# A change to a kernel

A Trainium2 kernel in Tile. Each change is traced through the code before it is run; then its result is given, and at the end why.

## The inputs

From the reference program:

~~~python
D_MODEL = 1024
BATCH = 1
SEQ = 256
DEPTH = 2
N_MIXERS = 2
SB_HEADS = 16
SB_HEAD_DIM = D_MODEL // SB_HEADS
Q_BLOCK = 128
D_RNN = (D_MODEL * 5) // 4
LRU_BLOCKS = 10
LRU_BLOCK_W = D_RNN // LRU_BLOCKS
CONV_W = 4
LRU_C = 8.0
D_FF = ((8 * D_MODEL // 3 + 127) // 128) * 128
N_SUB = 3
MACARON_W = 0.5
EPS = 1e-6
N_SB_LAYERS = (DEPTH + 1) // 2
N_LRU_LAYERS = DEPTH // 2
kernel_name = "hybrid_stickbreak_rglru_macaron_adaln"
_drawn_inputs = setup_inputs
def setup_inputs(seed: int = 0) -> dict:
    key = jax.random.key(seed)
    ks = jax.random.split(key, 24)
    D = D_MODEL
    f32 = jnp.float32
    nrm = lambda k, shape, s: jax.random.normal(k, shape, f32) * s
    x = nrm(ks[0], (BATCH, SEQ, D), 1.0)
    c = nrm(ks[1], (BATCH, D), 1.0)
    mod_w = nrm(ks[2], (DEPTH, D, N_SUB * 3 * D), 0.2 * D ** -0.5)
    mod_b = nrm(ks[3], (DEPTH, N_SUB * 3 * D), 0.05)
    norm_g = 1.0 + nrm(ks[4], (DEPTH, N_SUB, D), 0.02)
    ffn_w_gu = nrm(ks[5], (DEPTH, 2, D, 2 * D_FF), D ** -0.5)
    ffn_w_down = nrm(ks[6], (DEPTH, 2, D_FF, D), D_FF ** -0.5)
    sb_w_qkv = nrm(ks[7], (N_SB_LAYERS, D, 3 * D), D ** -0.5)
    sb_w_o = nrm(ks[8], (N_SB_LAYERS, D, D), D ** -0.5)
    lru_w_in = nrm(ks[9], (N_LRU_LAYERS, D, 2 * D_RNN), D ** -0.5)
    lru_conv_w = nrm(ks[10], (N_LRU_LAYERS, CONV_W, D_RNN), CONV_W ** -0.5)
    lru_conv_b = nrm(ks[11], (N_LRU_LAYERS, D_RNN), 0.02)
    lru_w_r = nrm(ks[12], (N_LRU_LAYERS, LRU_BLOCKS, LRU_BLOCK_W, LRU_BLOCK_W), LRU_BLOCK_W ** -0.5)
    lru_b_r = nrm(ks[13], (N_LRU_LAYERS, D_RNN), 0.1)
    lru_w_i = nrm(ks[14], (N_LRU_LAYERS, LRU_BLOCKS, LRU_BLOCK_W, LRU_BLOCK_W), LRU_BLOCK_W ** -0.5)
    lru_b_i = nrm(ks[15], (N_LRU_LAYERS, D_RNN), 0.1)
    a_c = jax.random.uniform(ks[16], (N_LRU_LAYERS, D_RNN), f32, 0.9, 0.999)
    a0 = a_c ** (1.0 / LRU_C)
    lru_lambda = jnp.log(a0) - jnp.log1p(-a0)
    lru_w_out = nrm(ks[17], (N_LRU_LAYERS, D_RNN, D), D_RNN ** -0.5)
    final_norm_g = 1.0 + nrm(ks[18], (D,), 0.02)
    return {"x": x, "c": c, "mod_w": mod_w, "mod_b": mod_b, "norm_g": norm_g,
            "ffn_w_gu": ffn_w_gu, "ffn_w_down": ffn_w_down,
            "sb_w_qkv": sb_w_qkv, "sb_w_o": sb_w_o,
            "lru_w_in": lru_w_in, "lru_conv_w": lru_conv_w, "lru_conv_b": lru_conv_b,
            "lru_w_r": lru_w_r, "lru_b_r": lru_b_r, "lru_w_i": lru_w_i, "lru_b_i": lru_b_i,
            "lru_lambda": lru_lambda, "lru_w_out": lru_w_out, "final_norm_g": final_norm_g}
def setup_inputs(seed=0):
    import zlib
    import numpy as np
    out = dict(_drawn_inputs(seed))
    spreads = {}
    factors = {'lru_b_r': 8.0, 'lru_b_i': 3.405, 'final_norm_g': 2.909}
    for name, (base, spread) in spreads.items():
        noise = np.random.default_rng([zlib.crc32(name.encode()), seed]).standard_normal(out[name].shape)
        drawn = base * np.exp(spread * noise) if base else spread * noise
        out[name] = __import__('jax').numpy.asarray(drawn.astype(out[name].dtype))
    for name, factor in factors.items():
        out[name] = (out[name] * factor).astype(out[name].dtype)
    return out
~~~

## The kernel

This version passes the check below. Parts that the changes do not touch are left out, as marked.

~~~python
from contextlib import ExitStack
import concourse.bass as bass
import concourse.tile as tile
from concourse import mybir
from concourse._compat import with_exitstack
F32 = mybir.dt.float32
F32R = mybir.dt.float32r
BF16 = mybir.dt.bfloat16
AF = mybir.ActivationFunctionType
ALU = mybir.AluOpType
PSUM = bass.MemoryType.PSUM
P = 128
T = 256
TX = T + 2
D = 1024
KD = D // P
DFF = 2816
NF = DFF // P
DR = 1280
NR = DR // P
NB = NR // 2
S = 384
# ... lines 23 to 26 left out
CH = 2048
HALF = 1024
SQ = 8
# ... lines 30 to 35 left out
AHEAD = {(1, 0): 3}
# ... lines 37 to 44 left out
OFF_BR = OFF_CB + NR
# ... lines 46 to 58 left out
CELL = P
LOOK, MARGIN = 6, 500.0
class Space:
    def __init__(self, name, cells, view, prev=()):
        self.name, self.cells, self.view, self.prev = name, cells, view, prev
        self.queue, self.head, self.live = [], 0, 0
# ... lines 65 to 67 left out
    def fit(self, n):
        best = None
        for a in range(self.cells - n + 1):
            part = self.free[a : a + n]
# ... lines 72 to 79 left out
class Buf:
    def __init__(self, space=None, n=1, ap=None, name=""):
        self.space, self.n, self.fixed, self.name = space, n, ap, name
        self.at, self.uses, self.hist, self.all, self.users = None, 0, {}, [], []
    def __call__(self):
        return self.fixed if self.fixed is not None else self.space.view(self.at, self.n)
# ... lines 86 to 97 left out
class Program:
    def __init__(self):
        self.ops, self.loads = [], {}
        self.pe = 0.0
    def op(self, eng, cost, fn, r=(), w=(), after=(), table=None, lat=None):
        o = Op()
        o.eng, o.cost, o.fn, o.table, o.lat = eng, cost, fn, table, lat
# ... lines 105 to 110 left out
        for acc, write in ((r, False), (w, True)):
            for b in acc:
                b, part = b if isinstance(b, tuple) else (b, None)
# ... lines 114 to 153 left out
    def schedule(self):
        ops = self.ops
# ... lines 156 to 190 left out
        table = None
# ... lines 192 to 195 left out
        head = {e: 0 for e in queue}
# ... lines 197 to 246 left out
        while len(order) < len(ops):
# ... lines 248 to 283 left out
            t, _, o = best
            cand[o.eng].remove(o)
            if o.eng == "ACT":
                if t - busy >= TABLE_NS and (gap is None or t - busy > gap[0]):
                    gap = (t - busy, o)
                if o.table is not None:
                    if o.table != table:
# ... lines 291 to 293 left out
                        table = o.table
# ... lines 295 to 326 left out
def c_act(n, psum=False, ptr=0):
# ... lines 328 to 330 left out
def c_mm(n, passes=3):
    return (432.0 if passes == 4 else 114.0 * passes) * max(n, 256) / 256
def c_dma(n, rate=RATE):
    return n * P * 4 / rate + 20.0
@with_exitstack
def trunk(ctx, tc, xT, cb, par, modw, gu0, gu, wdn, qk, wv, wo, win, wri, wout, out):
# ... lines 337 to 339 left out
    pr = Program()
    const = ctx.enter_context(tc.tile_pool(name="const", bufs=1))
    psum = ctx.enter_context(tc.tile_pool(name="ps", bufs=1, space=PSUM))
    def f32(ap):
        return ap.bitcast(F32)
    def ring(name, n, cols, dt=F32, pl=const, pitch=0):
        if pitch:
            whole = pl.tile([P, n * pitch], dt, tag=name, name=name)
# ... lines 348 to 351 left out
    banks, _ = ring("bank", 8, 512, pl=psum)
    banks.exclusive = True
    rawr, _ = ring("raw", 3, CH)
    modr, _ = ring("rawm", 4, D)
    def weights(name, odd):
        space, tiles = ring(name, 7, HALF + 32, F32R)
# ... lines 358 to 364 left out
    hxr, _ = ring("hx", 20, TX, F32R, pitch=320)
    const.tile([P, HKPAD], F32, tag="pad2", name="pad2")
    hkr, _ = ring("hk", 2, T, F32R)
    sqr, _ = ring("sq", 2, T)
    ssqr, _ = ring("ssq", 2, T)
    rmsr, _ = ring("rms", 1, T)
    rstr, _ = ring("rst", 1, T)
    hpr, _ = ring("hpre", 3, T)
    bcr, _ = ring("bc", 4, 2)
    tr, _ = ring("tr", 2, T)
    sgr, _ = ring("sg", 3, T)
    ar, at = ring("a", 3, T)
    xbr, xbt = ring("xb", 2, T + 4)
    phase = {"tiles": None, "stack": None, "now": -1}
    phases = []
    def new_phase(r_cells, f_cells, dts=(F32R, F32)):
        k = len(phases)
        prev = phases[-1]["spaces"] if phases else ()
        ph = {"size": (r_cells, f_cells), "dts": dts}
        def view(which):
            def v(at, n):
                enter(k)
                return phase["tiles"][which][:, at * CELL : (at + n) * CELL]
            return v
        ph["spaces"] = tuple(
            Space(f"ph{k}{n}", c, view(i), prev) for i, (n, c) in enumerate((("r", r_cells), ("f", f_cells))))
        phases.append(ph)
        return ph["spaces"]
    def enter(k):
# ... lines 394 to 399 left out
        pl = st.enter_context(tc.tile_pool(name=f"ph{k}", bufs=1, reuse_waits="tile"))
        tiles = []
        for n, c, dt in zip("rf", phases[k]["size"], phases[k]["dts"]):
            tiles.append(pl.tile([P, c * CELL], dt, name=f"arena{n}{k}") if c else None)
        phase.update(tiles=tiles, stack=st, now=k)
    def fixed(name, cols, dt=F32):
# ... lines 406 to 419 left out
    ntri = fixed("ntri", P, F32R)
    dve.tensor_copy(ntri, t32[:, :P])
    none_ = fixed("none", P, F32R)
    dve.tensor_copy(none_, t32[:, P:])
    ident = fixed("ident", P, BF16)
    mask = fixed("mask", T, BF16)
    pool.affine_select(at[1][:, :P], ones, [[1, P]], ALU.is_equal, 0.0, base=0, channel_multiplier=-1)
    dve.tensor_copy(ident, at[1][:, :P])
    pool.memset(at[2], 0.0)
    for o in (0, P):
        pool.affine_select(at[2][:, o : o + P], at[2][:, o : o + P], [[1, P]], ALU.is_gt, NEG,
                           base=0, channel_multiplier=-1)
    dve.tensor_copy(mask, at[2])
# ... lines 433 to 448 left out
    def dma(dst, src, n, w, after=(), lat=None, rate=RATE):
        return pr.op("DMA", c_dma(n, rate), lambda: sp.dma_start(dst(), src), w=w, after=after, lat=lat)
    def act_dma(dst, src, r, w, lat=2600.0):
        return pr.op("ACT", 60.0, lambda: act.dma_start(dst(), src), r, w, lat=lat)
    def A(o, i, f, n, r, w, table=None, psum=False, ptr=0, after=(), **kw):
        def fn():
            act.activation(o(), i(), f, **{k: (v() if callable(v) else v) for k, v in kw.items()})
        return pr.op("ACT", c_act(n, psum, ptr), fn, r, w, after, table)
    def V(fn, n, r, w, cost=None, ptr=0):
        return pr.op("DVE", cost or c_dve(n) + 62.0 * ptr, fn, r, w)
    def load(src, n, name, chain=None, size=HALF, plain=0, homes=(), behind=(), kind=Buf):
        homes = list(homes)
        raw = Buf(rawr, name=f"raw_{name}")
        part = None
# ... lines 463 to 465 left out
        for a in range(0, n, size):
            m = min(n - a, size)
            if chain is not None:
                part = a
                chain(lambda a=a, m=m: raw()[:, a : a + m], src[:, a : a + m], m, [(raw, a)])
            if len(res) < plain:
                res.append((raw, part))
                continue
            h, lo = (Set(homes.pop(0), 9) if homes else kind(ring_, name=f"{w}_{name}")
                     for ring_, w in ((whr, "wh"), (wlr, "wl")))
            def fh(h=h, a=a, m=m):
                act.activation(h()[:, :m], raw()[:, a : a + m], AF.Copy)
            def fl(h=h, lo=lo, a=a, m=m):
                dve.tensor_tensor(lo()[:, :m], raw()[:, a : a + m], f32(h()[:, :m]), ALU.subtract)
            pr.op("ACT", c_act(m), fh, [(raw, part)], [h], behind if res else ())
            V(fl, m, [(raw, part), h], [lo])
            res.append((h, lo))
        return res
    class Acc:
        def __init__(self, name):
            self.b = Buf(banks, name=name)
            self.started = False
        def group(self, part, o, w, wc, xs, xc, stop, parts=(None,), passes=(0, 1, 2)):
# ... lines 489 to 491 left out
            wh, wl = w
            xh, xl = xs
            def fn():
                seq = ((wh, xh), (wh, xl), (wl, xh))
                for n, i in enumerate(passes):
                    u, v = seq[i]
                    pe.matmul(o(b()), wc(u()), xc(v()), start=start and n == 0, stop=stop and n == len(passes) - 1,
                              skip_group_check=True)
            n = xs_n[0]
            rd = [wh, wl] + [(t, q) for t in (xh, xl) for q in parts]
            if not start:
                rd.append((b, "start"))
            wr = [(b, part)] + ([(b, "start")] if start else [])
            return pr.op("PE", c_mm(n, len(passes)), fn, rd, wr)
    xs_n = [T]
    def group32(acc, part, o, w, wc, x32, xc, n, stop):
# ... lines 508 to 510 left out
        pr.op("PE", c_mm(n, 4), lambda: pe.matmul(o(b()), wc(w()), xc(x32()), start=start, stop=stop, skip_group_check=True),
              [w, x32] + ([] if start else [(b, "start")]), [(b, part)] + ([(b, "start")] if start else []))
    def group(acc, part, o, w, wc, xs, xc, n, stop, parts=(None,)):
        xs_n[0] = n
        return acc.group(part, o, w, wc, xs, xc, stop, parts)
    def mod_tile(l, s, w, t, after=(), lat=None, rate=RATE, home=None, behind=()):
        m = mraw[l, s, w]
        raw = home or Buf(modr)
        load_ = dma(raw, modw[l, (s * 3 + w) * KD + t], D, [raw], after, lat, rate)
        def fn():
            dve.scalar_tensor_tensor(raw(), raw(), 1.0, cact(), ALU.mult, ALU.mult, accum_out=m()[:, t : t + 1])
        V(fn, D, [raw, cact] + list(behind), [raw, (m, t)])
        return load_
    def mod_final(l, s, w, t0=0, n=KD):
# ... lines 525 to 531 left out
        if w == 0:
            V(lambda: dve.tensor_tensor(fo(), mi(), col(b, n), ALU.add), n, rr + pp, ww)
            return
        V(lambda: dve.tensor_tensor(mi(), mi(), col(b, n), ALU.add), n, rr + pp, rr)
        if w == 1:
            g = OFF_NG + (l * 3 + s) * KD + t0
            V(lambda: dve.scalar_tensor_tensor(fo(), mi(), 1.0, col(g, n), ALU.add, ALU.mult), n, rr + pp, ww)
        else:
            wt = MAC if s != 1 else 1.0
            V(lambda: dve.tensor_scalar(fo(), mi(), 1.0, wt, ALU.add, ALU.mult), n, rr, ww)
    ssq, hcur, gcur, hkick = {}, {}, {}, {}
    def add_square(gen, d):
# ... lines 544 to 552 left out
        else:
            V(lambda: dve.tensor_tensor(a(), a(), q(), ALU.add), T, [q, a], [a])
    def rstd(gen):
        qs = ssq.pop(gen)
        b = Buf(banks)
        sign = 1.0
        if not isinstance(qs, tuple):
            t, y, sign = qs, (Buf(hkr), Buf(hkr)), -1.0
            A(y[0], t, AF.Copy, T, [t], [y[0]])
            V(lambda: dve.tensor_tensor(y[1](), t(), f32(y[0]()), ALU.subtract), T, [t, y[0]], [y[1]])
            def fn():
                for i in range(2):
                    pe.matmul(b()[:, :T], none_, y[i](), start=i == 0, stop=i == 1)
            pr.op("PE", c_mm(T, 2), fn, list(y), [b])
            qs = ()
        for i, q in enumerate(qs):
            q, c, h, o = (q[0], q[2], q[1], q[2]) if isinstance(q, tuple) and len(q) == 3 else \
                (*(q if isinstance(q, tuple) else (q, slice(0, T))), None, slice(0, T))
            pr.op("PE", c_mm(T, 4), lambda i=i, q=q, c=c, o=o: pe.matmul(
                b()[:, o], ones, q()[:, c], start=i == 0, stop=i == len(qs) - 1, skip_group_check=True),
# ... lines 573 to 575 left out
        A(r, lambda: b()[:, :T], AF.Ln, T, [b], [r], table="lnexp", psum=True, ptr=1, bias=eps_t, scale=sign / D)
        A(o, r, AF.Exp, T, [r], [o], table="lnexp", scale=-0.5)
        return o
    def scaled(gen, d):
        gs, sh = mfin[gen + (1,)], mfin[gen + (0,)]
        hi, lo = Buf(hxr), Buf(hxr)
        gcur.setdefault(gen, []).append((hi, lo))
        c = slice(d, d + 1)
        shc = lambda: sh()[:, c].to_broadcast([P, 2])
        A(lambda: hi()[:, T:], shc, AF.Copy, 2, [(sh, d)], [(hi, 1)])
        V(lambda: dve.tensor_tensor(lo()[:, T:], shc(), f32(hi()[:, T:]), ALU.subtract), 2, [(sh, d), (hi, 1)], [(lo, 1)])
        A(lambda: hi()[:, :T], x[d], AF.Copy, T, [x[d], (gs, d)], [(hi, 0)], ptr=1, scale=lambda: gs()[:, c])
        V(lambda: dve.scalar_tensor_tensor(lo()[:, :T], x[d](), gs()[:, c], f32(hi()[:, :T]), ALU.mult, ALU.subtract), T,
          [x[d], (gs, d), (hi, 0)], [(lo, 0)], ptr=1)
    def norm_chunk(gen, d, q, whole=False):
        gs, sh = mfin[gen + (1,)], mfin[gen + (0,)]
        hp, hi, lo = Buf(hpr), Buf(hxr), Buf(hxr)
        hcur.setdefault(gen, []).append((hi, lo))
        c = slice(d, d + 1)
        V(lambda: dve.scalar_tensor_tensor(hp(), x[d](), gs()[:, c], q(), ALU.mult, ALU.mult), T, [x[d], (gs, d), q], [hp], ptr=1)
        h = None
        if whole:
            h = Buf(hpr)
            A(h, hp, AF.Identity, T, [hp, (sh, d)], [h], ptr=1, bias=lambda: sh()[:, c])
        A(lambda: hi()[:, :T], hp, AF.Identity, T, [hp, (sh, d)], [hi], ptr=1, bias=lambda: sh()[:, c])
        V(lambda: dve.scalar_tensor_tensor(lo()[:, :T], hp(), sh()[:, c], f32(hi()[:, :T]), ALU.add, ALU.subtract), T,
          [hp, (sh, d), hi], [lo], ptr=1)
# ... lines 603 to 607 left out
    def other_copy(gen, after=()):
        h2, l2 = hkick[gen] = copies(*hcur[gen][0], after)
    def copies(hi, lo, after=()):
        h2, l2 = Buf(hkr), Buf(hkr)
        A(h2, lambda: f32(hi()[:, :T]), AF.Copy, T, [hi], [h2], after=after)
        V(lambda: dve.tensor_copy(l2(), f32(lo()[:, :T])), T, [lo, h2], [l2])
        return h2, l2
    def down(l, s, nxt, srcs, ys, nlast, hook=None, post=None, n32=0, kicks=(0,)):
        accs = [Acc(f"acc_{l}_{s}_{i}") for i in range(5)]
# ... lines 617 to 629 left out
        def residual(d):
            acc, j = place[d]
            m = 2 if nxt == "end" and d == KD - 1 else 1
            for h in range(m):
                w, v = slice(h * T // m, (h + 1) * T // m), h if m > 1 else None
                def fn(w=w):
                    dve.scalar_tensor_tensor(x[d]()[:, w], acc.b()[:, j * T + w.start : j * T + w.stop], gate()[:, d : d + 1],
                                             x[d]()[:, w], ALU.mult, ALU.add)
                V(fn, T // m, [(acc.b, j), (gate, d), (x[d], v)], [(x[d], v)], ptr=1)
            if m > 1:
                q = Buf(sqr)
                for h in range(m):
                    w = slice(h * T // m, (h + 1) * T // m)
# ... lines 643 to 648 left out
            else:
                A(x[d], x[d], AF.Copy, T, [x[d], pars], [x[d]], ptr=1, scale=lambda: col(OFF_FG + d))
        for c in range(n):
# ... lines 652 to 655 left out
            else:
                ws += load(srcs[c], CH, f"dn_{l}_{s}_{c}")
# ... lines 658 to 680 left out
    def kick_op(acc, j, key=None):
        b = acc.b
        pr.op("PE", 130.0, lambda: pe.matmul(b()[:, j * T : j * T + 64], zero[:, :P], ident[:, :64], start=False, stop=False,
                                             skip_group_check=True), [(b, "start")], [(b, j if key is None else key)])
    def up_first(gen, ws, scale=(1.0, 1.0)):
        gx = gcur.pop(gen)
        accs = {}
        for i, w in enumerate(ws):
            accs[i] = [Acc(f"first_{gen}_{i}_{g}") for g in range(2)]
# ... lines 690 to 704 left out
    def swiglu_tile(acc, y):
        b = acc.b
        sg, a = Buf(sgr), Buf(ar)
        A(sg, lambda: b()[:, :T], AF.Silu, T, [(b, (0, 0))], [sg], table="silu", psum=True)
        V(lambda: dve.tensor_tensor(a(), b()[:, T:], sg(), ALU.mult), T, [(b, (1, 0)), sg], [a])
        split(y, a, T)
    def split(y, a, n):
        A(y[0], a, AF.Copy, n, [a], [y[0]])
        V(lambda: dve.tensor_tensor(y[1](), a(), f32(y[0]()), ALU.subtract), n, [a, y[0]], [y[1]])
    def ffn(l, s, nxt, hook):
        j = 2 * l + (s == 2)
        if j == 0:
            rows, F = new_phase(88, 30, (F32, F32))
        else:
            R, _ = new_phase(2 * NF * 2 + AHEAD.get((l, s), 0) * 9, 0)
            ahead[l, s] = [R] * AHEAD.get((l, s), 0)
        ys = []
        def tile_out():
            ys.append((Buf(R, 2), Buf(R, 2)))
            return ys[-1]
        if j == 0:
            f0 = SQ
            accs = [Acc(f"g0_{f}") for f in range(SQ)]
            first_loads(F)
            q = rstd((0, 0))
            gb, goff, boff = gbias, OFF_NG, OFF_MB
            def early(k, w):
                if k == KD:
                    return
                last[:] = [mod_tile(0, 0, w, k, last, LAT0 if k < 3 + w else LAT1, RATE0, Buf(rows, 8), [gbias] if k == w == 0 else [])]
# ... lines 735 to 741 left out
            def plain_group(acc, g, raw, part, c0):
                b, start = acc.b, g == 0
                acc.started = True
                pr.op("PE", c_mm(T, 4), lambda: pe.matmul(b()[:, g * T : (g + 1) * T], raw()[:, c0 : c0 + P], h0(),
                                                          start=start, stop=False, skip_group_check=True),
                      [(raw, part), h0] + ([] if start else [(b, "start")]),
                      [(b, (g, 0))] + ([(b, "start")] if start else []))
            xq, xq_parts = Buf(F, 14, name="xq"), (range(1, 2), range(2, 4), range(4, KD))
            def normed(ks, after=()):
                d0, n = ks[0], len(ks)
                pr.op("DVE", c_dve(n * T), lambda: dve.tensor_tensor(
# ... lines 753 to 755 left out
            def first_chunk(k):
                part = [ks[0] for ks in xq_parts if k in ks][0]
                gs, sh = mfin[0, 0, 1], mfin[0, 0, 0]
                hp, hi, lo = Buf(hpr), Buf(hxr), Buf(hxr)
                hcur.setdefault((0, 0), []).append((hi, lo))
                xk = lambda: (xq()[:, (k - 1) * T : k * T])
                for o in (lambda: hi()[:, :T], hp):
                    copied = A(o, xk, AF.Identity, T, [(xq, part), (gs, k), (sh, k)], [hp if o is hp else hi], ptr=2,
                      scale=lambda: gs()[:, k : k + 1], bias=lambda: sh()[:, k : k + 1])
                V(lambda: dve.tensor_tensor(lo()[:, :T], hp(), f32(hi()[:, :T]), ALU.subtract), T, [hp, hi], [lo])
# ... lines 766 to 768 left out
            for k in range(KD):
                if k == 0:
                    h0 = norm_chunk((0, 0), k, q, PLAIN > 0)
                    warm(LATE, [pr.last_pe])
# ... lines 773 to 790 left out
                for f in range(SQ):
# ... lines 792 to 799 left out
                        if k in KICK0 and f == g == 0:
                            kick_op(accs[f], 0, (0, 0))
            chained(lambda: pars()[:, NP0:], par, NPAR - NP0, [(pars, 1)])
            R, _ = new_phase(2 * NF * 2, 0)
            for f in range(SQ):
                swiglu_tile(accs[f], tile_out())
            other_copy((0, 0), [pr.last_pe])
        else:
            f0 = NFIRST
            def first_out(g, gr, gc, u, ur, uc):
                sg, a = Buf(sgr), Buf(ar)
                A(sg, g, AF.Silu, T, [g, gr], [sg], table="silu", ptr=1, bias=gc)
                V(lambda: dve.scalar_tensor_tensor(a(), u(), uc(), sg(), ALU.add, ALU.mult), T, [u, ur, sg], [a], ptr=1)
                split(tile_out(), a, T)
            for (g, gr, gc), (u, ur, uc) in up_first((l, s), [load(gu[j, f], CH, f"gu_{j}_{f}") for f in range(f0)]):
                first_out(g, gr, gc, u, ur, uc)
        for f in range(f0, NF):
            hook(f)
            acc = Acc(f"g_{j}_{f}")
            up(acc, load(gu[j, f], CH, f"gu_{j}_{f}", chained if j == 0 and f == f0 else None), (l, s), f == (f0 + 1 if j == 0 else f0))
            swiglu_tile(acc, tile_out())
# ... lines 821 to 827 stand in the diff
        V(lambda: dve.tensor_scalar(nlam(), col(OFF_LAM, NR), -1.0, 0.0, ALU.mult, ALU.max), NR, [pars], [nlam])
        V(lambda: dve.tensor_tensor(lam(), lam(), nlam(), ALU.add), NR, [lam, nlam], [lam])
        V(lambda: dve.tensor_scalar(nsp(), lam(), -LRU_C, None, ALU.mult), NR, [lam], [nsp])
        V(lambda: dve.tensor_scalar(psp(), lam(), LRU_C, None, ALU.mult), NR, [lam], [psp])
        vs, qs, zs, ws_, os_, firsts = {}, {}, {}, {}, {}, []
        def v_load(fp):
            vs[fp] = (Acc(f"v{fp}"), load(wv[fp], CH, f"v{fp}", kind=Moving))
        def v_mm(fp):
            acc, w = vs[fp]
            b = acc.b
            for k in range(KD):
                for tb in range(2):
                    c0 = (k % 4) * 256
                    hh, hl = hcur[l, s][k]
                    wh, wl = w[k // 4]
                    start = not acc.started
                    acc.started = True
                    def fn(start=start, k=k, tb=tb, hh=hh, hl=hl, wh=wh, wl=wl, c0=c0, b=b):
                        o = b()[:, tb * T : (tb + 1) * T]
                        for n, (u, v) in enumerate(((hh, wh), (hh, wl), (hl, wh))):
                            pe.matmul(o, u()[:, tb * P : (tb + 1) * P], v()[:, c0 : c0 + 256], start=start and n == 0,
                                      stop=k == KD - 1 and n == 2, skip_group_check=True)
                    pr.op("PE", c_mm(T), fn, [wh, wl, hh, hl] + ([] if start else [(b, "start")]),
                          [(b, tb)] + ([(b, "start")] if start else []))
                    if fp and k == tb == 0:
                        kick_op(acc, 0, 0)
        def v_out(fp):
            acc, _ = vs[fp]
            b = acc.b
            y = Buf(R, 4, name=f"vh{fp}"), Buf(R, 4, name=f"vl{fp}")
            rd = [(b, 0), (b, 1)]
            A(y[0], b, AF.Copy, 512, rd, [y[0]], psum=True)
            V(lambda: dve.tensor_tensor(y[1](), b(), f32(y[0]()), ALU.subtract), 512, rd + [y[0]], [y[1]])
# ... lines 861 to 863 left out
        def q_proj(f):
            if f == 0:
                firsts.append(up_first((l, s), [q_load(i) for i in range(NFIRST)], (0.125, 1.0)))
            y = qs[f] = Buf(R, 4, name=f"qh{f}"), Buf(R, 4, name=f"ql{f}")
            if f < NFIRST:
                def put(g, t, rd, c):
                    cols = slice(g * T, (g + 1) * T)
                    A(lambda: y[0]()[:, cols], t, AF.Identity, T, [t, rd], [(y[0], g)], ptr=1, bias=c)
                    V(lambda: dve.scalar_tensor_tensor(y[1]()[:, cols], t(), c(), f32(y[0]()[:, cols]), ALU.add,
                                                       ALU.subtract), T, [t, rd, (y[0], g)], [(y[1], g)])
                for g, v in enumerate(next(firsts[0])):
                    put(g, *v)
                return
            acc = Acc(f"qk{f}")
            up(acc, q_load(f), (l, s), True)
            def put2(g, scale):
                b, rd = acc.b, (acc.b, (g, 0))
                cols = slice(g * T, (g + 1) * T)
                A(lambda: y[0]()[:, cols], lambda: b()[:, cols], AF.Copy, T, [rd], [(y[0], g)], psum=True, scale=scale)
                V(lambda: dve.scalar_tensor_tensor(y[1]()[:, cols], b()[:, cols], scale, f32(y[0]()[:, cols]), ALU.mult,
                                                   ALU.subtract), T, [rd, (y[0], g)], [(y[1], g)])
# ... lines 885 to 961 stand in the diff
                bi = lambda e=e, rows=rows: b()[rows, e * T : (e + 1) * T]
                A(lambda rows=rows: oh()[rows, :], bi, AF.Copy, T, [b], [(oh, e)], psum=True)
                V(lambda rows=rows, bi=bi: dve.tensor_tensor(ol()[rows, :], bi(), f32(oh()[rows, :]), ALU.subtract), T,
                  [b, (oh, e)], [(ol, e)])
        def v_proj(fp):
            v_load(fp)
            v_mm(fp)
            v_out(fp)
        def q(f):
# ... lines 971 to 1005 stand in the diff
                values(7)
        down(l, s, nxt, [wo[:, 2 * c : 2 * c + 2, :].rearrange("p k d -> p (k d)") for c in range(4)],
             lambda k: (os_[k], slice(0, T)), 2, lambda c: hook(8 + c), tail, kicks=())
    def rglru(l, s, nxt):
        N32 = 0
        KEEP, TAPACT, SQACT = 2, False, (4,)
        R, F = new_phase(8 * (NB - N32), 86 - 4 * KEEP)
        xc, rr, th, gt, sig, wg, firsts = {}, {}, {}, {}, [], {}, []
        def of(t, n):
            return t[n // 2], n % 2, slice((n % 2) * T, (n % 2 + 1) * T)
        def conv(n, evict=None, acc=None):
            if n % 2 == 0:
                xc[n // 2] = Buf(F, 4)
            c, e, cs = of(xc, n)
            if acc is None:
                xb = Buf(xbr)
                evict(n % 2, xb)
                src, rd, own = (lambda a, m: xb()[:, 4 - a : 4 - a + m]), [xb], True
            else:
                b, o = acc.b, (n % 2) * T
                src, rd, own = (lambda a, m: b()[:, o : o + m]), [(b, (n % 2, 0))], False
            if TAPACT or acc is not None:
                A(lambda: c()[:, cs], lambda: src(0, T), AF.Identity, T, rd + [pars], [(c, e)], ptr=2, psum=acc is not None,
                  scale=lambda: col(OFF_CW + 3 * NR + n), bias=lambda: col(OFF_CB + n))
            else:
                V(lambda: dve.tensor_scalar(c()[:, cs], src(0, T), col(OFF_CW + 3 * NR + n), col(OFF_CB + n), ALU.mult,
                                            ALU.add), T, rd + [pars], [(c, e)], ptr=2)
            for tap in range(3):
                back = 3 - tap
                z = 0 if own else back
                def fn(tap=tap, back=back, z=z):
                    u = c()[:, e * T + z : (e + 1) * T]
                    dve.scalar_tensor_tensor(u, src(back, T - z), col(OFF_CW + tap * NR + n), u, ALU.mult, ALU.add)
                V(fn, T, rd + [pars, (c, e)], [(c, e)], ptr=1)
        def gates(n):
# ... lines 1041 to 1047 left out
            if e == 0:
                rr[n // 2], th[n // 2] = Buf(F, 4), Buf(F, 4)
            r, t = rr[n // 2], th[n // 2]
            for g in range(2):
                c0 = (n % 4) * 256 + g * P
                b, start = acc.b, g == 0
                pr.op("PE", c_mm(T, 4), lambda g=g, c0=c0, start=start: pe.matmul(
                    b()[:, g * T : (g + 1) * T], w()[:, c0 : c0 + P], c()[:, cs], start=start, stop=True,
                    skip_group_check=True), [w, (c, e)] + ([] if start else [(b, "start")]),
                    [(b, g)] + ([(b, "start")] if start else []))
            i = Buf(sgr)
            sig.append(A(lambda: r()[:, cs], lambda: b()[:, :T], AF.Sigmoid, T, [(b, 0), pars], [(r, e)], table="sig",
                         psum=True, ptr=1, bias=lambda: col(OFF_BR + n)))
            sig.append(A(i, lambda: b()[:, T:], AF.Sigmoid, T, [(b, 1), pars], [i], table="sig", psum=True, ptr=1,
                         bias=lambda: col(OFF_BI + n)))
            sig.append(A(lambda: t()[:, cs], lambda: r()[:, cs], AF.Tanh, T, [(r, e), psp], [(t, e)], table="sig", ptr=1,
                         scale=lambda: psp()[:, n : n + 1]))
            V(lambda: dve.tensor_tensor(c()[:, cs], c()[:, cs], i(), ALU.mult), T, [(c, e), i], [(c, e)])
        def xb_proj(n2):
            if n2 == 0:
                firsts.append(up_first((l, s), [
# ... lines 1069 to 1081 left out
        def gate_proj(n2):
# ... lines 1083 to 1088 left out
            g = gt[n2] = Buf(F, 4)
            A(g, b, AF.Copy, 2 * T, [(b, (0, 0)), (b, (1, 0))], [g], psum=True)
# ... lines 1091 to 1099 left out
        def decay(n2):
            r, t, q = rr[n2], th[n2], Buf(F, 4)
            for e in range(2):
                n, cs = 2 * n2 + e, slice(e * T, (e + 1) * T)
                exps.append(A(lambda cs=cs: r()[:, cs], lambda cs=cs: r()[:, cs], AF.Exp, T, [(r, e), nsp], [(r, e)],
                              table="exp", ptr=1, scale=lambda n=n: nsp()[:, n : n + 1], after=sig))
# ... lines 1106 to 1110 left out
            V(lambda: dve.scalar_tensor_tensor(t(), q(), 1.0, t(), ALU.add, ALU.mult), 2 * T, [q] + tt, tt)
        def scan(n2):
            r, t, c = rr[n2], th[n2], xc[n2]
            tt, cc = [(t, 0), (t, 1)], [(c, 0), (c, 1)]
            sqs.append(A(t, t, AF.Sqrt, 2 * T, tt, tt, table="sqrt", after=exps))
            V(lambda: dve.tensor_tensor(c(), c(), t(), ALU.mult), 2 * T, cc + tt, cc)
            for e in range(2):
                cs = slice(e * T, (e + 1) * T)
                V(lambda cs=cs: dve.tensor_tensor_scan(t()[:, cs], r()[:, cs], c()[:, cs], 0.0, ALU.mult, ALU.add), T,
                  [(c, e), (r, e)], [(t, e)], 600.0)
        def output(n2):
            g, t = gt[n2], th[n2]
            tt = [(t, 0), (t, 1)]
            if n2 >= NB - KEEP:
                b, g = g, rr[n2]
                rg = [(g, 0), (g, 1)]
                A(g, b, AF.Gelu_apprx_tanh, 2 * T, [(b, (0, 0)), (b, (1, 0))], rg, table="gelu", psum=True, after=sqs)
            else:
                rg = [g]
                A(g, g, AF.Gelu_apprx_tanh, 2 * T, [g], [g], table="gelu", after=sqs)
# ... lines 1131 to 1133 left out
            else:
                y = Buf(R, 4), Buf(R, 4)
                A(y[0], t, AF.Copy, 2 * T, tt, [y[0]])
                pr.op("DVE", c_dve(2 * T), lambda: dve.tensor_tensor(y[1](), t(), f32(y[0]()), ALU.subtract), tt + [y[0]], [y[1]],
                      lat=LASTY if n2 == NB - 1 else None)
            for e in range(2):
                ys.append((y, slice(e * T, (e + 1) * T)))
# ... lines 1141 to 1150 left out
    def final():
        q = rstd("end")
        def put(d0, n, queue):
# ... lines 1154 to 1156 left out
            if queue == "SP":
                pr.op("DMA", c_dma(n * T), lambda: sp.dma_start(out[:, d0 : d0 + n, :], o), xs, [])
# ... lines 1159 to 1163 left out
    def chained(dst, src, n, w, rate=RATE, lat=LAT0):
        last[:] = [dma(dst, src, n, w, last, lat, rate)]
    spare = Buf(banks)
    def warm(n, after=()):
        def fn():
            for _ in range(n):
                pe.matmul(spare()[:, :T], zero[:, :P], zero, start=True, stop=True, skip_group_check=True)
        pr.op("PE", n * 109.0, fn, [], [spare], after)
    def first_loads(F):
        c, b = Buf(modr), [Buf(banks), Buf(banks)]
        act_dma(lambda: c()[:1, :], cb, [], [c], 300.0)
        def cond(h, after=()):
            cs = slice(h * 512, (h + 1) * 512)
            A(lambda: cact()[:, cs], b[h], AF.Silu, 512, [b[h]], [(cact, h)], table="silu", psum=True, after=after)
        warm(EARLY)
        for h in range(2):
            cs = slice(h * 512, (h + 1) * 512)
            pr.op("PE", 1870.0, lambda h=h, cs=cs: pe.matmul(b[h]()[:, :], ones[:1, :], c()[:1, cs], start=True, stop=True),
                  [c], [b[h]])
        cond(0)
        warm(MID, [pr.last_pe])
        pairs = []
        for h, (scalar_, vector_, extra) in enumerate(((0, 2, 0), (2, 0, NP0))):
            d = 4 * h
            a0, n = d * T, 4 * T + extra
            chained(lambda a0=a0, n=n: xall[:, a0 : a0 + n], xT[:, a0 : a0 + n], n, x[d : d + 4] + [(pars, 0)] * h, RATE0)
            sq = Buf(F, 8)
            v0 = vector_ * T
            V(lambda sq=sq, a0=a0, v0=v0: dve.tensor_tensor(
                sq()[:, v0 : v0 + 2 * T], xall[:, a0 + v0 : a0 + v0 + 2 * T], xall[:, a0 + v0 : a0 + v0 + 2 * T], ALU.mult),
              2 * T, x[d + vector_ : d + vector_ + 2], [(sq, "V")])
            for i in (scalar_, scalar_ + 1):
                o = A(lambda sq=sq, i=i: sq()[:, i * T : (i + 1) * T], x[d + i], AF.Square, T, [x[d + i]], [(sq, i)])
            if h == 1:
                cond(1, [o])
            p = Buf(F, 4)
            V(lambda sq=sq, p=p: dve.tensor_tensor(p(), sq()[:, : 2 * T], sq()[:, 2 * T :], ALU.add), 2 * T,
              [(sq, "V"), (sq, scalar_), (sq, scalar_ + 1)], [p])
            if h == 0:
                pairs += [(p, slice(0, T)), (p, slice(T, 2 * T))]
            else:
                one = Buf(F, 2)
                fold = V(lambda p=p: dve.tensor_tensor(one(), p()[:, :T], p()[:, T:], ALU.add), T, [p], [one])
                pairs.append((one, slice(0, T)))
        ssq[0, 0] = tuple(pairs)
        pr.op("DVE", 80.0, lambda: dve.scalar_tensor_tensor(gbias(), col(OFF_MB + KD, KD), 1.0, col(OFF_NG, KD), ALU.add,
                                                            ALU.mult), [(pars, 0)], [gbias], [fold])
# ... lines 1211 to 1218 stand in the diff
        def fn(pos):
            if pos < lo:
                return
            done[0] += r * (pos - done[1] if len(done) > 1 else 1)
            done[1:] = [pos]
            while todo and (done[0] >= 1.0 or (pos >= hi and len(parts) * KD - len(todo) < due[ph])):
                done[0] -= 1.0
                key, t = todo.pop(0)
                mod_tile(*key, t, after=[pr.last_pe])
                if t == KD - 1:
                    mod_final(*key)
        return fn
    ahead = {}
    ffn(0, 0, (0, 1), hook(0))
    attention(0, 1, (0, 2), hook(1))
    ffn(0, 2, (1, 0), hook(2))
    ffn(1, 0, (1, 1), hook(3))
    rglru(1, 1, (1, 2))
    assert not todo
    ffn(1, 2, "end", lambda f: None)
    final()
    order = pr.schedule()
    for o in order:
        for t in pr.loads.get(o, []):
            act.preload_act_table_set(TABLES[t])
        o.fn()
    phase["stack"].close()
def _layout(i):
    import numpy as np
    def cols(v):
# ... lines 1249 to 1252 left out
    par = np.concatenate(
        [cols(i[n]) for n in ("norm_g", "mod_b", "final_norm_g", "lru_conv_w", "lru_conv_b", "lru_b_r", "lru_b_i",
# ... lines 1255 to 1259 left out
    a["gu0"] = c(gu[0, :, :, :, :SQ].transpose(0, 1, 3, 2, 4)).reshape(KD, P, SQ * 2 * P)
# ... lines 1261 to 1273 left out
def kernel(**inputs):
# ... lines 1275 to 1280 left out
    for name in _INS:
        a = laid[name]
        arrays[f"in_{name}"] = a
        args.append(nc.dram_tensor(f"in_{name}", a.shape, mybir.dt.from_np(a.dtype), kind="ExternalInput").ap())
    args.append(nc.dram_tensor("out_0", (P, KD, T), F32, kind="ExternalOutput").ap())
# ... lines 1286 to 1290 left out
~~~

## The check

Each version is built for the chip and then run in the instruction-level simulator with its race detector on. The run must end, and the outputs must be finite and agree with the reference within bounds. A version can fail by a data race, a semaphore race, a deadlock, NaN or inf, wrong values, a read of memory that it has not written, or a refusal by the build. The simulator fills memory that was never written with NaN and refuses most reads of bytes that still belong to an earlier tile. Tile gives a tile its slot at its first write; tiles of one tag take their slots in the order in which the code first writes them, while other ready work may be reordered; a deadlock over slots is found when the kernel is built. The race detector takes semaphore waits and drains, with what follows from them, as order. Queue order serves between TensorE's matmuls and transposes, except in the row-tile case below; on another engine it does not order a compute instruction's write after an earlier compute instruction's read, whatever the distance. It also counts as data races, when nothing orders them, two engines on one PSUM bank and 32-partition quadrant, reads included; two matmuls from different row tiles of one tiling mode into one bank and quadrant; and two Pool instructions in which different Q7 cores both read or both write the same 16 partitions, the cores being counted from each operand's start partition. A wait on an engine's compute instruction covers its earlier compute instructions. Most reads of SBUF or PSUM bytes last written under another tensor's name are refused, padding included.

## Change 1, to the kernel above

~~~diff
--- before.py
+++ after.py
@@ -821,7 +821,7 @@
         down(l, s, nxt, [wdn[j, :, 2 * c : 2 * c + 2, :].rearrange("p k d -> p (k d)") for c in range(NF // 2)],
              lambda k: (ys[k], slice(0, T)), 2, lambda c: hook(NF + 2 * c), kicks=())
     def attention(l, s, nxt, hook):
-        R, F = new_phase(88, 24)
+        R, F = new_phase(94, 24)
         A(lam, lambda: col(OFF_LAM, NR), AF.Abs, NR, [pars], [lam], after=[pr.last_pe])
         A(lam, lam, AF.Exp, NR, [lam], [lam], table="lnexp", scale=-1.0)
         A(lam, lam, AF.Ln, NR, [lam], [lam], table="lnexp", bias=1.0)
@@ -885,77 +885,92 @@
             for g in range(2):
                 put2(g, (0.125, 1.0)[g])
         W2 = 2 * S
-        BL = (slice(0, T), slice(T, S))
+        BL = (slice(0, 2 * T), slice(2 * T, 2 * S))
+        NC = (2 * T, T)
         def blk(ap, i):
-            return ap.rearrange("p (e s) -> p e s", e=2)[:, :, BL[i]]
-        def hd(ap, e):
-            return ap[:, e * S : (e + 1) * S]
-        def scores(fs):
-            ops = []
-            for f in fs:
-                qh, ql = qs.pop(f)
-                zs[f] = Buf(banks), Buf(banks)
-                def masked(b):
-                    def fn():
-                        diag = b().rearrange("p (e t) -> p e t", e=2)[:, :, :P]
-                        pe.matmul(diag, ident, mask.rearrange("p (e t) -> p e t", e=2), start=True, stop=False,
-                                  skip_group_check=True)
-                    pr.op("PE", c_mm(T, 1), fn, [], [b])
-                def products(zb=zs[f], qh=qh, ql=ql):
+            return ap[:, BL[i]]
+        def first(ap):
+            return ap.rearrange("p (e t) -> p e t", e=2)[:, :, :P]
+        def second(ap):
+            return ap.rearrange("p (e t) -> p e t", e=2)[:, :, P:]
+        def scores(c):
+            fs = (2 * c, 2 * c + 1)
+            pairs = [qs.pop(f) for f in fs]
+            for e in range(2):
+                zs[c, e] = Buf(banks), Buf(banks)
+            def masked(b, i):
+                def fn():
+                    diag, m = b()[:, :T], mask
+                    if i == 0:
+                        diag, m = first(b()), mask.rearrange("p (f t) -> p f t", f=2)
+                    pe.matmul(diag, ident, m, start=True, stop=False, skip_group_check=True)
+                pr.op("PE", c_mm(T, 1), fn, [], [b])
+            for e in range(2):
+                for i in range(2):
+                    masked(zs[c, e][i], i)
+            zb = [zs[c, e] for e in range(2)]
+            def products():
+                for j, (qh, ql) in enumerate(pairs):
                     for i, (kc, qc) in enumerate(((slice(T, T + P), slice(0, T)), (slice(T + P, 2 * T), slice(P, T)))):
+                        m = NC[i] // 2
                         for n, (v, w) in enumerate(((qh, qh), (qh, ql), (ql, qh))):
                             for e in range(2):
                                 rows = slice(e * 64, (e + 1) * 64)
-                                pe.matmul(zb[e]()[:, BL[i]], v()[rows, kc], w()[rows, qc], start=False,
-                                          stop=i == 1 and n == 2, skip_group_check=True)
-                for e in range(2):
-                    masked(zs[f][e])
-                ops.append((products, [qh, ql], list(zs[f])))
-            def whole():
-                for fn, _, _ in ops:
-                    fn()
-            pr.op("PE", 460.0 + 510.0 * len(fs), whole, [q for _, r, _ in ops for q in r], [z for _, _, w in ops for z in w])
-            for f in fs:
-                softplus(f)
-        def softplus(f):
-            u = Buf(F, 6, name=f"u{f}")
+                                pe.matmul(zb[e][i]()[:, j * m : (j + 1) * m], v()[rows, kc], w()[rows, qc], start=False,
+                                          stop=j == 1 and n == 2, skip_group_check=True)
+            pr.op("PE", 460.0 + 510.0 * len(fs), products, [q for r in pairs for q in r], [z for zz in zb for z in zz])
             for e in range(2):
-                A(lambda e=e: hd(u(), e), lambda b=zs[f][e]: b()[:, :S], AF.Abs, S, [zs[f][e]], [(u, e)], psum=True)
+                softplus(c, e)
+        def softplus(c, e):
+            u = Buf(F, 6, name=f"u{c}{e}")
+            for i in range(2):
+                A(lambda i=i: blk(u(), i), lambda b=zs[c, e][i], i=i: b()[:, : NC[i]], AF.Abs, NC[i], [zs[c, e][i]], [(u, i)],
+                  psum=True)
             A(u, u, AF.Exp, W2, [u], [u], table="lnexp", scale=-1.0)
             A(u, u, AF.Ln, W2, [u], [u], table="lnexp", bias=1.0)
-            for e in range(2):
-                V(lambda e=e, b=zs[f][e]: dve.scalar_tensor_tensor(hd(u(), e), b()[:, :S], 0.0, hd(u(), e), ALU.max, ALU.add),
-                  S, [zs[f][e], (u, e)], [(u, e)])
-            y = ws_[f] = Buf(R, 6, name=f"sh{f}"), Buf(R, 6, name=f"sl{f}")
+            for i in range(2):
+                V(lambda i=i, b=zs[c, e][i]: dve.scalar_tensor_tensor(blk(u(), i), b()[:, : NC[i]], 0.0, blk(u(), i), ALU.max,
+                                                                      ALU.add),
+                  NC[i], [zs[c, e][i], (u, i)], [(u, i)])
+            y = ws_[c, e] = Buf(R, 6, name=f"sh{c}{e}"), Buf(R, 6, name=f"sl{c}{e}")
             split(y, u, W2)
-        def sums(f):
-            sp_ = ws_.pop(f)
-            w = Buf(F, 6, name=f"w{f}")
-            def head(e):
-                b = zs[f][e]
+        def sums(c, e):
+            sp_ = ws_.pop((c, e))
+            w = Buf(F, 6, name=f"w{c}{e}")
+            def part(i):
+                b = zs[c, e][i]
                 def fn():
                     for j, q in enumerate(sp_):
-                        pe.matmul(b()[:, :S], ntri, hd(q(), e), start=False, stop=False, skip_group_check=True)
-                        pe.matmul(b()[:, P:T], none_, hd(q(), e)[:, T:], start=False, stop=j == 1, skip_group_check=True)
-                pr.op("PE", c_mm(S, 2) + c_mm(P, 2), fn, list(sp_), [b])
-                A(lambda: hd(w(), e), lambda: b()[:, :S], AF.Exp, S, [b], [(w, e)], table="lnexp", psum=True)
-            for e in range(2):
-                head(e)
-            zs.pop(f)
-            y = os_[f] = Buf(R, 6, name=f"wh{f}"), Buf(R, 6, name=f"wl{f}")
-            split(y, w, W2)
+                        pe.matmul(b()[:, : NC[i]], ntri, blk(q(), i), start=False, stop=i == j == 1, skip_group_check=True)
+                    if i == 0:
+                        for j, q in enumerate(sp_):
+                            pe.matmul(second(b()), none_, q()[:, BL[1]].rearrange("p (f t) -> p f t", f=2),
+                                      start=False, stop=j == 1, skip_group_check=True)
+                pr.op("PE", c_mm(NC[i], 2) + c_mm(T, 2) * (i == 0), fn, list(sp_), [b])
+                A(lambda: blk(w(), i), lambda: b()[:, : NC[i]], AF.Exp, NC[i], [b], [(w, i)], table="lnexp", psum=True)
+            for i in range(2):
+                part(i)
+            zs.pop((c, e))
+            if e == 0:
+                os_[c, "w"] = Buf(R, 12, name=f"wh{c}"), Buf(R, 12, name=f"wl{c}")
+            y = os_[c, "w"]
+            cols = slice(e * W2, (e + 1) * W2)
+            A(lambda: y[0]()[:, cols], w, AF.Copy, W2, [w], [(y[0], e)])
+            V(lambda: dve.tensor_tensor(y[1]()[:, cols], w(), f32(y[0]()[:, cols]), ALU.subtract), W2, [w, (y[0], e)], [(y[1], e)])
         def values(f):
-            wh, wl = os_.pop(f)
+            wh, wl = os_[f // 2, "w"]
             vh, vl = vs[f // 2]
             b = Buf(banks)
             def fn():
                 for tb in range(2):
                     vc = slice(tb * T + (f % 2) * P, tb * T + (f % 2 + 1) * P)
-                    o = b() if tb == 0 else b().rearrange("p (e t) -> p e t", e=2)[:, :, P:]
+                    o = b() if tb == 0 else second(b())
+                    m = NC[tb] // 2
+                    at = BL[tb].start + (f % 2) * m
                     for i, (u, v) in enumerate(((vh, wh), (vh, wl), (vl, wh))):
-                        pe.matmul(o, u()[:, vc], blk(v(), tb), start=tb == 0 and i == 0, stop=i == 2,
-                                  skip_group_check=True)
-            pr.op("PE", c_mm(512) + c_mm(T), fn, [vh, vl, wh, wl], [b])
+                        pe.matmul(o, u()[:, vc], v().rearrange("p (e s) -> p e s", e=2)[:, :, at : at + m],
+                                  start=tb == 0 and i == 0, stop=i == 2, skip_group_check=True)
+            pr.op("PE", c_mm(512) + c_mm(T), fn, [vh, vl] + [(q, e) for q in (wh, wl) for e in range(2)], [b])
             oh, ol = os_[f] = Buf(R, 2, name=f"oh{f}"), Buf(R, 2, name=f"ol{f}")
             for e in range(2):
                 rows = slice(e * 64, (e + 1) * 64)
@@ -971,35 +986,35 @@
             hook(f)
             q_proj(f)
         q(0)
+        q(1)
         v_proj(0)
-        q(1)
-        scores((0, 1))
+        q(2)
+        scores(0)
+        q(3)
         v_proj(1)
-        q(2)
-        sums(0)
-        q(3)
-        sums(1)
-        scores((2, 3))
+        sums(0, 0)
+        sums(0, 1)
+        scores(1)
+        q(4)
+        q(5)
+        v_proj(2)
         values(0)
-        v_proj(2)
-        q(4)
-        sums(2)
+        sums(1, 0)
         values(1)
-        q(5)
-        sums(3)
-        scores((4, 5))
+        sums(1, 1)
+        scores(2)
         q(6)
         values(2)
-        sums(4)
+        sums(2, 0)
+        values(3)
+        sums(2, 1)
         q(7)
-        values(3)
-        sums(5)
-        scores((6, 7))
+        scores(3)
         v_proj(3)
+        sums(3, 0)
         values(4)
-        sums(6)
+        sums(3, 1)
         values(5)
-        sums(7)
         def tail(c):
             if c == 1:
                 values(6)
@@ -1211,8 +1226,8 @@
     parts = [(0, 0, 2), (0, 1, 1), (0, 1, 0), (0, 1, 2), (0, 2, 1), (0, 2, 0), (0, 2, 2)]
     parts += [(1, i, w) for i in range(3) for w in (1, 0, 2)]
     todo = [(key, t) for key in parts for t in range(KD)]
-    rate = {0: (1.25, SQ, 30), 1: (1.5, 0, 8), 2: (1.3, 0, 32), 3: (1.3, 0, 32)}
-    due = {0: 24, 1: 48, 2: 72, 3: len(todo)}
+    rate = {0: (1.4, SQ, 30), 1: (1.25, 0, 8), 2: (1.3, 0, 32), 3: (1.3, 0, 32)}
+    due = {0: 28, 1: 48, 2: 72, 3: len(todo)}
     def hook(ph):
         r, lo, hi = rate[ph]
         done = [0.0]
~~~

### Trace

1. Hunks in order.
 - Attention's R arena goes from 88 to 94 cells; F stays at 24.
 - `BL`, `NC`, `blk`, `first` and `second` replace the per-head layout.
 - `scores(c)` gives each (c,e) two banks, one per key block, each holding both f of a pair.
 - `softplus` and `sums` work per (c,e).
 - `os_[c,"w"]` is a 12-cell hi/lo pair, and `values` indexes it.
 - The call sequence changes.
 - `rate` changes for hooks 0 and 1, and `due` for hook 0.

2. Arena space. 94+24 = 118 cells of 512 B. `new_phase(88, 30, ...)` is also 118. `rglru` has R = 8*5 = 40 and F = 86-8 = 78, again 118. Each phase is its own pool in `enter`, so the largest arena does not grow. No space refusal comes from this line.

3. Layout numbers. S=384, W2=768. `BL[0]` is 0:512 and `BL[1]` is 512:768, with widths 512 and 256, equal to `NC = (2 * T, T)`. `u` has 6 cells = 768 columns, so Abs over i=0 and i=1 writes all 768 before the whole-buffer Exp. No unwritten column is read there.

4. Are all bank columns initialised properly?
 - For i=0, `first(b())` is columns 0:128 and 256:384, and the mask is viewed as [P,2,128], each half a triangle from the two `affine_select` calls. `start=True` clears the bank's bits and sets those columns.
 - Products j=0 write 0:256 and j=1 write 256:512 with `start=False`. Columns 0:128 and 256:384 add to the mask; 128:256 and 384:512 have clear bits and overwrite. That is the has_written behaviour the Trainium skill gives under PSUM.
 - For i=1, the mask fills 0:256, and products add to 0:128 and 128:256.
 - Operand widths: `qc` is 256 then 128, equal to `m`. No stale data is added.

5. Could two row tiles meet in one bank? Products for e use rows 0:64 or 64:128 and write `zb[e][i]`, so a bank receives only one 64-row tile. The mask, `ntri` and `none_` matmuls use all 128 rows, another tiling mode. The list comprehension `zb = [zs[c, e] for e in range(2)]` gives four distinct banks. The suspected row-tile conflict is absent.

6. Do the sums compute the same thing?
 - The old code added `ntri` over all 384 columns, and `none_` times block 1 into 128:256.
 - The new i=0 adds `ntri` over 512 columns (one bank, N=512, legal). It then adds `none_` times `q()[:, BL[1]]` as [P,2,128] into `second(b())`, which is 128:256 and 384:512. Column f*128+t of block 1 meets f*256+128+t, the same head and query.
 - i=1 adds only `ntri`. `stop=i == j == 1` is true only at i=1, j=1; for i=0 the last `none_` matmul stops. No start flag clears z.
 - Values are preserved.

7. `os_[c,"w"]`: 12 cells = 1536 columns, with e writing e*768:(e+1)*768. It is created at e=0, and `y` is fetched for both e. In `values`, "(e s)" gives s=768.
 - f=0: tb=0 reads 0:256 and tb=1 reads 512:640.
 - f=1: 256:512 and 640:768.
 - f=6 repeats f=0 with c=3.
 - `BL[tb].start + (f % 2) * m` matches the layout of step 3. Output is 2*256=512 for tb=0 and `second(b())`, 2*128, for tb=1, where queries 128:256 accumulate. Reads name both (q,e) parts. The local `at` shadows the tile list only inside `fn`.

8. Is everything produced before it is used?
 - q(0), q(1) precede scores(0); q2, q3 precede scores(1); q4, q5 scores(2); q6, q7 scores(3).
 - values(0) follows sums(0,1) and v_proj(0). values(2) follows sums(1,1) and v_proj(1). values(4) follows sums(2,1) and v_proj(2).
 - The tail's values(6) follows sums(3,1) and v_proj(3).
 - `hd` has no remaining caller in the printed lines. No missing key is found.

9. Can the R ring block? Live cells in program order:
 - q0, q1, v0, q2 give 32.
 - scores(0) frees 16 and adds 24, giving 40. q3 and v1 give 56.
 - sums(0,0) and (0,1) free 24 and add 24, so 56. scores(1) gives 64. q4, q5, v2 give 88. values(0) adds 4, giving 92.
 - sums(1,0) frees 12 and wants 24: 104 > 94. `wh1` or `wl1` must wait.
 - What frees space? The PE part of values(1), the last reader of `wh0`, `wl0` and v0. It reads neither new buffer and needs a PSUM bank, not R. Its two 12-cell holes fit exactly, so fragmentation does not matter.
 - Its evacuations into `oh1`/`ol1` come later than `wl1` but do not gate it.
 - Middle trip: at values(2), 84 are live; sums(2,0) takes it to 96, and values(3)'s PE part frees 32.
 - Last trip: v0 to v2 are shrinking and no further q follows, so it is lower.
 - The scheduler's allocation lines are left out. On the printed dependences no cycle forms.

10. Banks. Four z banks are live after each scores. Beside them stand v2, values(0) and values(1) at worst: 7 of 8. Before scores(2) both sums(1,·) have issued, so z1 can drain. `down` has five accumulators plus values(6) and values(7): 7. F needs two u and one or two w, at most 24 cells. None of these closes a cycle.

11. Engine ordering on banks. ACT Abs, DVE max-add, PE sums and ACT Exp all touch the bank through its tile, whose same-bank accesses by two engines are serialised. DVE takes one PSUM input in `scalar_tensor_tensor` and one SBUF input. The SBUF operands of this `scalar_tensor_tensor` start at partition 0, and `values` evacuation is unchanged. No bank race appears.

12. Hooks. Hook 0 at 1.4 advances faster than at 1.25, so parts (0,0,2), (0,1,1), (0,1,0) finish no later; `due` 28 forces at least those 24. Hook 1 at 1.25 over positions 0..7 adds 10, giving at least 38, past the 32 that the gate (0,1,2) needs before attention's `down`; position 8 forces 48. Hook 3 still empties `todo`. The storage of `mfin` is left out.

13. Weighing. Indexing, flags, shapes and write-before-read all close. The riskiest new access is the 12-cell `wh`/`wl` allocation of sums(1,0), closed by values(1)'s matmul op, which reads only `os_[0,"w"]` and v0 and frees them. The remaining doubt is the unprinted scheduler meeting the tight R ring. The forecast is a pass, with a deadlock or allocation failure as the main alternative.

Verdict before the run: it passes the check (chance of passing: 84 in 100).

### Result

The version passed the check. It also gave the right result on a Trainium2 chip.

## Why change 1 passed

A near version failed with a data race:

~~~text
PsumBankConflict: PSUM bank conflict (core 0): PE WRITE(bank2_65) and the earlier PE WRITE(bank2_65) both use PSUM bank 2, partitions 0-31, and nothing orders them: the earlier instruction is PE instruction #1795 and engine PE is only synchronized with PE instructions through #1766. PSUM collision: two Tensor Engine matmuls from different row tiles (stationary operands at SBUF partitions 64 and 0, tiling mode 64x128) write the same PSUM bank quadrant (partitions 0-127 and 0-127) without ordering. The PE array runs different row tiles of one tiling mode concurrently; on trn2 this is NRT error 1004 (PSUM_COLLISION) at 4 or more fp32 columns per matmul and silently wrong sums at 1-2 columns.
[cut]
~~~

From that version to this one (the hunks that bear on the fault; 6 others are left out):

~~~diff
--- before.py
+++ after.py
@@ -894,52 +894,50 @@
         def second(ap):
             return ap.rearrange("p (e t) -> p e t", e=2)[:, :, P:]
-        def scores(fs):
-            ops = []
-            for f in fs:
-                qh, ql = qs.pop(f)
-                zs[f] = Buf(banks), Buf(banks)
-                def masked(b, i):
-                    def fn():
-                        diag, m = b()[:, :T], mask
-                        if i == 0:
-                            diag, m = first(b()), mask.rearrange("p (e t) -> p e t", e=2)
-                        pe.matmul(diag, ident, m, start=True, stop=False, skip_group_check=True)
-                    pr.op("PE", c_mm(T, 1), fn, [], [b])
+        def scores(c):
+            fs = (2 * c, 2 * c + 1)
+            pairs = [qs.pop(f) for f in fs]
+            for e in range(2):
+                zs[c, e] = Buf(banks), Buf(banks)
+            def masked(b, i):
+                def fn():
+                    diag, m = b()[:, :T], mask
+                    if i == 0:
+                        diag, m = first(b()), mask.rearrange("p (f t) -> p f t", f=2)
+                    pe.matmul(diag, ident, m, start=True, stop=False, skip_group_check=True)
+                pr.op("PE", c_mm(T, 1), fn, [], [b])
+            for e in range(2):
                 for i in range(2):
-                    masked(zs[f][i], i)
-                ops.append((zs[f], qh, ql))
-            def product(pair, e, i, n):
-                zb, qh, ql = pair
-                kc, qc = ((slice(T, T + P), slice(0, T)), (slice(T + P, 2 * T), slice(P, T)))[i]
-                v, w = ((qh, qh), (qh, ql), (ql, qh))[n]
-                rows, m = slice(e * 64, (e + 1) * 64), NC[i] // 2
-                pe.matmul(zb[i]()[:, e * m : (e + 1) * m], v()[rows, kc], w()[rows, qc], start=False,
-                          stop=e == 1 and n == 2, skip_group_check=True)
-            def whole():
-                for turn in range(2):
-                    for i in range(2):
-                        for n in range(3):
+                    masked(zs[c, e][i], i)
+            zb = [zs[c, e] for e in range(2)]
+            def products():
+                for j, (qh, ql) in enumerate(pairs):
+                    for i, (kc, qc) in enumerate(((slice(T, T + P), slice(0, T)), (slice(T + P, 2 * T), slice(P, T)))):
+                        m = NC[i] // 2
+                        for n, (v, w) in enumerate(((qh, qh), (qh, ql), (ql, qh))):
                             for e in range(2):
-                                product(ops[turn ^ e], e, i, n)
-            pr.op("PE", 460.0 + 510.0 * len(fs), whole, [q for _, h, l_ in ops for q in (h, l_)], [z for zb, _, _ in ops for z in zb])
-            for f in fs:
-                softplus(f)
-        def softplus(f):
-            u = Buf(F, 6, name=f"u{f}")
+                                rows = slice(e * 64, (e + 1) * 64)
+                                pe.matmul(zb[e][i]()[:, j * m : (j + 1) * m], v()[rows, kc], w()[rows, qc], start=False,
+                                          stop=j == 1 and n == 2, skip_group_check=True)
+            pr.op("PE", 460.0 + 510.0 * len(fs), products, [q for r in pairs for q in r], [z for zz in zb for z in zz])
+            for e in range(2):
+                softplus(c, e)
+        def softplus(c, e):
+            u = Buf(F, 6, name=f"u{c}{e}")
             for i in range(2):
-                A(lambda i=i: blk(u(), i), lambda i=i, b=zs[f][i]: b()[:, : NC[i]], AF.Abs, NC[i], [zs[f][i]], [(u, i)], psum=True)
+                A(lambda i=i: blk(u(), i), lambda b=zs[c, e][i], i=i: b()[:, : NC[i]], AF.Abs, NC[i], [zs[c, e][i]], [(u, i)],
+                  psum=True)
             A(u, u, AF.Exp, W2, [u], [u], table="lnexp", scale=-1.0)
             A(u, u, AF.Ln, W2, [u], [u], table="lnexp", bias=1.0)
             for i in range(2):
-                V(lambda i=i, b=zs[f][i]: dve.scalar_tensor_tensor(blk(u(), i), b()[:, : NC[i]], 0.0, blk(u(), i), ALU.max,
-                                                                   ALU.add),
-                  NC[i], [zs[f][i], (u, i)], [(u, i)])
-            y = ws_[f] = Buf(R, 6, name=f"sh{f}"), Buf(R, 6, name=f"sl{f}")
+                V(lambda i=i, b=zs[c, e][i]: dve.scalar_tensor_tensor(blk(u(), i), b()[:, : NC[i]], 0.0, blk(u(), i), ALU.max,
+                                                                      ALU.add),
+                  NC[i], [zs[c, e][i], (u, i)], [(u, i)])
+            y = ws_[c, e] = Buf(R, 6, name=f"sh{c}{e}"), Buf(R, 6, name=f"sl{c}{e}")
             split(y, u, W2)
-        def sums(f):
-            sp_ = ws_.pop(f)
-            w = Buf(F, 6, name=f"w{f}")
+        def sums(c, e):
+            sp_ = ws_.pop((c, e))
+            w = Buf(F, 6, name=f"w{c}{e}")
             def part(i):
-                b = zs[f][i]
+                b = zs[c, e][i]
                 def fn():
                     for j, q in enumerate(sp_):
~~~

Scores multiplies per-head slices of 64 partitions: `rows = slice(e * 64, (e + 1) * 64)` puts the stationary `v()[rows, kc]` at partition 0 or 64. These are two row tiles of one tiling mode. By the skill's PSUM page and by the message, TensorE queue order is not enough when different row tiles write one bank and quadrant.

This version indexes the bank by head: `zb[e][i]()[:, j * m : (j + 1) * m]`. The columns inside a bank differ by `j`, the member of the pair, so all six products in a bank use the same 64 rows. The two heads land in `zs[c, 0]` and `zs[c, 1]`, which are separate pairs of banks. The mask, `ntri` and `none_` matmuls use all 128 rows and are not of that mode.

The near version wrote `zb[i]()[:, e * m : (e + 1) * m]`, with banks per `f`. Both heads shared each bank, and `ops[turn ^ e]` only delayed the second head's visit to the next turn. The message reports stationary operands at 64 and 0, mode 64x128, in bank 2. The earlier write is PE instruction #1795, and PE is synchronized with PE instructions only through #1766. The colliding pair is likely a turn-1 product against a turn-0 product of the other head. Alternating the turns supplied spacing, not order.

The trace in hindsight. The forecast was right. Step 5 decided it: "a bank receives only one 64-row tile" is the protection that the near version lacked.

Step 9 is false at "so it is lower". By its own counting, scores(3) reaches 72, v3 80, sums(3,0) 92 and values(4) 96. That equals the middle trip's 96 and exceeds 94, until sums(3,1) frees 12.

Step 10's "at worst: 7 of 8" leaves out the q accumulators. Four z banks plus q4, q5, v2, values(0) and values(1) make 9 requests in call order if nothing has drained, assuming q4 and q5 each use an `Acc`. Earlier ones can drain first.

The R ring and bank arguments rested on the unprinted scheduler. The pass settles both doubts, along with the unprinted `mfin` storage in step 12.

To carry over. When score matmuls on 64-row slices are repacked into shared PSUM banks, check for each bank that all its products come from one row tile; interleaving the row tiles in time does not order them.
